# A change to a kernel

A Trainium2 kernel in Tile. Each change is traced through the code before it is run; then its result is given, and at the end why.

## The inputs

From the reference program:

~~~python
D_MODEL = 1024
BATCH = 1
SEQ = 256
DEPTH = 2
CHUNK = 64
D_FF = 2816
MIX_W = 256
N_BRANCH = 4
S5_GROUPS = 16
S5_GROUP_CH = MIX_W // S5_GROUPS
S5_STATE = 64
POOL_WINDOWS = (2, 4, 8, 16)
POOL_GROUP_CH = MIX_W // len(POOL_WINDOWS)
RW_HEAD = 64
RW_HEADS = MIX_W // RW_HEAD
RW_W_RANK = 64
RW_A_RANK = 64
RW_G_RANK = 128
RW_GN_EPS = 64e-5
CONV_W = 3
NORM_EPS = 1e-6
SPLIT_POINTS = tuple(MIX_W * i for i in range(1, 9))
IN_WIDTH = 8 * MIX_W + N_BRANCH * D_MODEL
kernel_name = 'hybrid_gated_s5_pool_rwkv7_shortconv_macaron'
~~~

The reference program's inputs, by name, type and shape:

~~~text
x: float32 [1, 256, 1024]
ffn1_norm: float32 [2, 1024]
ffn1_w_gate: float32 [2, 1024, 2816]
ffn1_w_up: float32 [2, 1024, 2816]
ffn1_w_down: float32 [2, 2816, 1024]
mix_norm: float32 [2, 1024]
w_in: float32 [2, 1024, 6144]
s5_lambda_re: float32 [2, 16, 64]
s5_lambda_im: float32 [2, 16, 64]
s5_log_dt: float32 [2, 16]
s5_b_re: float32 [2, 16, 64, 16]
s5_b_im: float32 [2, 16, 64, 16]
s5_c_re: float32 [2, 16, 16, 64]
s5_c_im: float32 [2, 16, 16, 64]
s5_d: float32 [2, 256]
s5_w_glu: float32 [2, 256, 256]
pool_w: float32 [2, 4, 64, 64]
pool_scale: float32 [2, 256]
rwkv_mu_rkv: float32 [2, 3, 256]
rwkv_mu_wag: float32 [2, 3, 1024]
rwkv_w0: float32 [2, 256]
rwkv_w1: float32 [2, 1024, 64]
rwkv_w2: float32 [2, 64, 256]
rwkv_a0: float32 [2, 256]
rwkv_a1: float32 [2, 1024, 64]
rwkv_a2: float32 [2, 64, 256]
rwkv_g1: float32 [2, 1024, 128]
rwkv_g2: float32 [2, 128, 256]
rwkv_k_k: float32 [2, 256]
rwkv_k_a: float32 [2, 256]
rwkv_r_k: float32 [2, 4, 64]
rwkv_ln_w: float32 [2, 256]
rwkv_ln_b: float32 [2, 256]
conv_w: float32 [2, 3, 256]
w_branch: float32 [2, 4, 256, 1024]
w_out: float32 [2, 1024, 1024]
ffn2_norm: float32 [2, 1024]
ffn2_w_gate: float32 [2, 1024, 2816]
ffn2_w_up: float32 [2, 1024, 2816]
ffn2_w_down: float32 [2, 2816, 1024]
final_norm: float32 [1024]
~~~

## The kernel

This version passes the check below. Parts that the changes do not touch are left out, as marked.

~~~python
import math
from contextlib import ExitStack
import concourse.bass as bass
import concourse.tile as tile
from concourse import mybir
from concourse._compat import with_exitstack
F32 = mybir.dt.float32
F32R = mybir.dt.float32r
BF16 = mybir.dt.bfloat16
AF = mybir.ActivationFunctionType
ALU = mybir.AluOpType
PSUM = bass.MemoryType.PSUM
DRAM = bass.MemoryType.DRAM
D = 1024
F = 2816
S = 256
L = 2
# ... lines 18 to 21 left out
C = 64
NCH = S // C
EM05 = math.exp(-0.5)
MAGIC = 12582912.0
CONST_COLS = {}
def _const_layout():
    off = 0
    for name, n in (("ident", 128), ("mask", 128), ("blkones", 128), ("blk2", 2), ("id64", 64),
                    ("lvl", 6 * 64), ("invc", 32), ("winv", 2), ("sgn", 1)):
        CONST_COLS[name] = (off, n)
        off += n
# ... lines 33 to 39 stand in the diff
NG = 4
def wA(n=1):
    return ("A", n, 0)
def wC(n=1):
    return ("C", n, 0)
def wB(n=0, banks=0):
    return ("B", n, banks)
class Flow:
    def __init__(self, nwp):
        self.steps = []
        self.units = []
        self.threads = []
        self.nwp = nwp
        self.now = -1
        self.phase = "A"
        self.banks = NB
    def step(self, fn, units=(), work=True):
        for u in units:
            if u not in self.units:
                self.units.append(u)
            u.last = len(self.steps)
        self.steps.append((fn, tuple(units), work))
    def spawn(self, gen):
        self.threads.append([None, gen])
        self._advance(self.threads[-1])
# ... lines 65 to 77 left out
                    continue
                ph, at, banks = th[0]
                if ph == phase and at <= self.now and banks <= self.banks:
                    self._advance(th)
                    again = True
    def _convert(self):
        while True:
            while self.nload < min(len(self.units), self.nconv + NRAW) and self.units[self.nload].can_load():
                self.units[self.nload].load()
                self.nload += 1
# ... lines 88 to 94 stand in the diff
    def run(self):
        self.nconv = self.nload = 0
        for self.pos, (fn, units, work) in enumerate(self.steps):
            if work:
                self.now += 1
                self._run("A")
                self._convert()
                self._run("C")
                for u in units:
                    assert self.units.index(u) < self.nconv
            fn()
            if work:
                self._run("B")
        while self.threads:
            self.now += 1
            self._run("A")
            self._run("C")
            self._run("B")
@with_exitstack
def trunk_kernel(ctx: ExitStack, tc: tile.TileContext, a, out, dbg=None):
    nc = tc.nc
    ve, sc, gp, pe = nc.vector, nc.scalar, nc.gpsimd, nc.tensor
    sp = nc.sync
    per = ctx.enter_context(tc.tile_pool(name="per", bufs=1))
    raw = ctx.enter_context(tc.tile_pool(name="raw", bufs=NRAW))
    wp = ctx.enter_context(tc.tile_pool(name="wp", bufs=NWP))
    scr = ctx.enter_context(tc.tile_pool(name="scr", bufs=1))
    small = ctx.enter_context(tc.tile_pool(name="small", bufs=2))
    dram = ctx.enter_context(tc.tile_pool(name="dram", bufs=1, space=DRAM))
    pa = ctx.enter_context(tc.tile_pool(name="pa", bufs=4, space=PSUM))
    pp = ctx.enter_context(tc.tile_pool(name="pp", bufs=NB, space=PSUM))
    ctx.enter_context(tc.manual_schedule())
    fl = Flow(NWP)
    spawn = fl.spawn
    cst = per.tile([128, NCONST], F32, name="cst")
    x = [per.tile([128, D], F32, name=f"x{t}") for t in range(2)]
    def cc(name):
        o, n = CONST_COLS[name]
        return cst[:, o:o + n]
# ... lines 134 to 144 stand in the diff
        return pp.tile([128, 512], F32, name=name, tag="pb")
    def free(n=1):
        fl.banks += n
        assert fl.banks <= NB
    def acc():
        return pa.tile([128, 512], F32, name="acc", tag="acc")
    def split(dh, dl, src):
        sc.activation(dh, src, AF.Copy)
        ve.tensor_tensor(out=dl, in0=src, in1=dh.bitcast(F32), op=ALU.subtract)
# ... lines 154 to 163 stand in the diff
            W, k0, nk, c0, n = self.spec
            self.r = raw.tile([128, nk, n], F32, name="raw", tag="raw")
            sp.dma_start(out=self.r,
                         in_=W[k0 * 128:(k0 + nk) * 128, c0:c0 + n].rearrange("(k p) f -> p k f", p=128))
        def convert(self):
# ... lines 169 to 175 stand in the diff
        pe.matmul(ps, lhsT=ll, rhs=wh, start=False, stop=last)
    def mmu(ps, lh, ll, u, ktot):
        for k in range(u.nk):
            kk = u.k0 + k
            mm3(ps, lh(kk), ll(kk), u.h[:, k], u.l[:, k], kk == 0, kk == ktot - 1)
    def transposes(b, src, nb):
# ... lines 182 to 262 stand in the diff
        def enter():
            fp = es.enter_context(tc.tile_pool(name=f"ffn{l}{which}", bufs=1))
# ... lines 265 to 284 stand in the diff
            transposes(b, hd, nk)
            yield wA(1)
            split(st["hh"][t][:, k0:k0 + nk], st["hl"][t][:, k0:k0 + nk],
                  b[:, :n].rearrange("p (a q) -> p a q", q=128))
            free()
        for c0 in range(0, F, 512):
            n = min(512, F - c0)
            P, sl = {}, {}
            def go(w, t, u, P=P, sl=sl, c0=c0, n=n):
                def f():
                    if (w, t) not in P:
                        P[w, t] = acc()
                    mmu(P[w, t][:, :n], lxh(t), lxl(t), u, 8)
                    if u.k0 + u.nk == 8:
                        spawn(act(t, P[w, t], n, sl) if w == 0 else hid(t, P[w, t], c0, n, sl))
# ... lines 300 to 341 stand in the diff
    LG = L * G
    s5t = {}
    def s5_discretise(tp):
        keep = ("ar", "ai", "cfr", "cfs", "m8", "c8", "s8")
        room = []
        for nm_, n_ in (("vb", 16), ("vt", 18), ("ca", 18)):
            big = tp.tile([128, n_, LG], F32, name="d_" + nm_, tag=nm_)
            room += [big[:, i] for i in range(n_)]
        def T(nm):
            if nm in keep:
                return per.tile([128, LG], F32, name="s5_" + nm, tag="s5_" + nm)
            return room.pop()
        lam = tp.tile([64, 2, ST], F32, name="lam")
# ... lines 355 to 358 left out
        gp.dma_start(out=ldt, in_=a["s5_log_dt"].rearrange("l g -> (l g)").partition_broadcast(128))
        two = T("two")
        gp.memset(two, 2.0)
        yield wB(10, 1)
        p = bank()
        pe.transpose(p[:, :64], lam.rearrange("q d p -> q (d p)"), ident[:64, :64])
        yield wA(1)
        lr, li = T("lr"), T("li")
        ve.tensor_copy(lr, p[:, 0:32])
        ve.tensor_copy(li, p[:, 32:64])
        free()
# ... lines 370 to 386 left out
        yield from exp_("dt", ldt, dt)
        lrdt, th = mul(T("lrdt"), lr, dt), mul(T("th"), li, dt)
        yield from exp_("mag", lrdt, mag)
        k, r = T("k"), T("r")
        ve.tensor_scalar(k, th, 1.0 / (2 * math.pi), MAGIC, op0=ALU.mult, op1=ALU.add)
# ... lines 392 to 397 left out
        ve.tensor_scalar(r, r, 0.25, None, op0=ALU.mult)
# ... lines 399 to 403 left out
        ve.scalar_tensor_tensor(out=s, in0=s, scalar=1.0, in1=r, op0=ALU.add, op1=ALU.mult)
# ... lines 405 to 408 left out
        ve.tensor_scalar(c, c, 1.0, None, op0=ALU.add)
# ... lines 410 to 414 left out
        for _ in range(2):
# ... lines 416 to 426 left out
        ve.scalar_tensor_tensor(out=pi, in0=li, scalar=-1.0, in1=inv, op0=ALU.mult, op1=ALU.mult)
# ... lines 428 to 442 left out
        for _ in range(3):
            double(s8, c8)
        s5t.update(ar=ar, ai=ai, cfr=cfr, cfs=cfs, m8=m8, c8=c8, s8=s8)
    def s5_prepare(l, tp):
# ... lines 447 to 461 left out
        for half, nm in ((0, "re"), (1, "im")):
# ... lines 463 to 466 left out
        for k_, nm in ((0, "re"), (1, "im"), (2, "re")):
# ... lines 468 to 502 left out
        gp.tensor_scalar(TS, TS, sgn, None, op0=ALU.mult)
# ... lines 504 to 525 left out
        sc.activation(X[:, 1], pCv[:, 1], AF.Copy)
        free()
        yield wA(24)
        for q in range(4):
            qs = slice(4 * q, 4 * q + 4)
            q2 = slice(4 * (q % 2), 4 * (q % 2) + 4)
            if q % 2 == 0:
                kp = tp.tile([16, 8, 128], F32, name="kp", tag="kp")
                LKt = tp.tile([128, 8, 8, GC], F32, name="LKt", tag="LKt")
                gp.memset(LKt, 0.0)
            vb = tp.tile([128, 4, GC, 8], F32, name="vb", tag="vb")
            vt = tp.tile([128, 4, GC, 9], F32, name="vt", tag="vt")
            ca = tp.tile([128, 4, GC, 9], F32, name="ca", tag="ca")
            for gq in range(4):
                g = 4 * q + gq
                s3 = [128, GC, 8]
                def pwr(t_):
                    return t_[:, g, 7::-1].unsqueeze(1).to_broadcast(s3)
                def bb(i):
                    return BB[:, i, g].unsqueeze(2).to_broadcast(s3)
# ... lines 546 to 548 left out
            for gq in range(4):
                g = 4 * q + gq
                s3 = [128, GC, 9]
                tp_(ca[:, gq], PR[:, g].unsqueeze(1).to_broadcast(s3), X[:, 0, g].unsqueeze(2).to_broadcast(s3))
                tp_(vt[:, gq], PIN[:, g].unsqueeze(1).to_broadcast(s3), X[:, 1, g].unsqueeze(2).to_broadcast(s3))
            tp_(ca, ca, vt, ALU.add)
            gp.tensor_copy(CA[:, qs], ca[:, :, :, 1:9])
            yield wB(10, 2)
            p = bank()
            for gq in range(4):
                pe.transpose(p[:, gq * 128:(gq + 1) * 128], vb[:, gq].rearrange("p h i -> p (h i)"), ident)
            p2 = bank()
# ... lines 561 to 566 left out
            sc.activation(LS[:, qs, 0:128], pv, AF.Copy)
            ve.tensor_copy(LS[:, qs, 128:192], pv[:, :, 0:64])
            ve.tensor_copy(kp[:, q2], p2[0:16].rearrange("p (g s) -> p g s", g=4))
            free(2)
            if q % 2 == 0:
                continue
            yield wA(2)
            for j in range(8):
                sp.dma_start(out=LKt[j::8, :, j:].rearrange("p g i h -> p g (i h)"), in_=kp[:, :, 0:128 - 16 * j])
                yield wA(1)
            yield wA(3)
# ... lines 578 to 584 stand in the diff
            return st["mp"].tile(shape, dt, name=nm, tag="e", bufs=NE)
        def ft(shape, nm):
            return st["mp"].tile(shape, F32, name=nm, tag="f", bufs=NF)
        def e2(nm):
# ... lines 589 to 595 stand in the diff
            spawn(pool())
# ... lines 597 to 620 stand in the diff
                        P[t] = acc()
                    mmu(P[t], lxh(t), lxl(t), u, 8)
# ... lines 623 to 683 stand in the diff
        Y = {}
        def ysplit(b, src):
            h, lo = et([128, 2, S], f"yh{b}", F32R), et([128, 2, S], f"yl{b}", F32R)
            split(h, lo, src)
            Y[b] = (h, lo)
        def dump(nm, src):
            if dbg is not None and l == 0:
                sp.dma_start(out=dbg[nm].rearrange("(j p) t -> p j t", p=128), in_=src)
        def rwkv():
            yield wA(1)
            om = small.tile([128, 6], F32, name="om")
            r0, _ = vrow["rwkv_mu_rkv"]
            gp.tensor_scalar(om, vec[:, r0 + 6 * l:r0 + 6 * l + 6], -1.0, 1.0, op0=ALU.mult, op1=ALU.add)
            lw = et([128, 2, MW], "lw")
            sp.dma_start(out=lw[0:64, 0], in_=a["rwkv_w2"][l])
            sp.dma_start(out=lw[64:128, 0], in_=a["rwkv_a2"][l])
            sp.dma_start(out=lw[:, 1], in_=a["rwkv_g2"][l])
            def tshift(ps, i, nm):
                z = e2(nm)
                for j in range(2):
                    sc.activation(z[:, j], ps[:, j], AF.Copy, scale=om[:, 2 * i + j:2 * i + j + 1])
                for j in range(2):
                    ve.scalar_tensor_tensor(out=z[:, j, 1:], in0=ps[:, j, :S - 1],
                                            scalar=col(l, "rwkv_mu_rkv", 2 * i + j),
                                            in1=z[:, j, 1:], op0=ALU.mult, op1=ALU.add)
                return z
            yield from until("r")
            yield wA(1)
            r_ = tshift(got["r"], 0, "r")
            free()
            yield wA(1)
            k_ = tshift(got["k"], 1, "k")
            free()
            kk, sq = e2("kk"), e2("sq")
            for j in range(2):
                ve.tensor_scalar(kk[:, j], k_[:, j], col(l, "rwkv_k_k", j), None, op0=ALU.mult)
            yield wA(1)
            sc.activation(sq, kk, AF.Square)
            yield wB(1, 1)
            sp_ = bank("ssq")
# ... lines 724 to 729 left out
            rn = small.tile([128, 8], F32, name="rn")
            ve.tensor_scalar(rn, sp_[:, 0:8], 1e-24, None, op0=ALU.max)
            free()
            gp.tensor_tensor(out=rn, in0=rn, in1=cmin, op=ALU.pow)
            yield wA(3)
            rx = et([128, 8, 64], "rx")
            ve.tensor_copy(rx, rn.unsqueeze(2).to_broadcast([128, 8, 64]))
            yield wB(1, 1)
            nb = bank("nb").rearrange("p (j t) -> p j t", j=2)
            for t in range(2):
                for j in range(2):
                    o = (2 * t + j) * 2
                    pe.matmul(nb[:, j, t * 128:(t + 1) * 128], lhsT=rx[:, o:o + 2].rearrange("p h s -> p (h s)"),
                              rhs=ident, start=True, stop=True)
            yield wA(1)
            tt(kk, nb, kk)
            free()
            yield from until("v")
# ... lines 748 to 760 stand in the diff
            sig, aa, gg = e2("sig"), e2("aa"), e2("gg")
            rows = (slice(0, 64), slice(64, 128), slice(0, 128))
            for i, (o_, nm) in enumerate(((sig, "rwkv_w0"), (aa, "rwkv_a0"), (gg, None))):
                yield wB(1, 1)
                p = bank("lr").rearrange("p (j t) -> p j t", j=2)
                for j in range(2):
                    pe.matmul(p[:, j], lhsT=lw[rows[i], i // 2, j * 128:(j + 1) * 128], rhs=z[rows[i], i // 2],
                              start=True, stop=True)
                yield wA(1)
                if nm:
                    for j in range(2):
                        sc.activation(o_[:, j], p[:, j], AF.Sigmoid, bias=col(l, nm, j))
                else:
                    sc.activation(o_, p, AF.Copy)
                free()
            L0 = ft([128, 2, 8, C], "L0")
            L1 = ft([128, 2, 8, C], "L1")
            v8 = lambda t_: t_.rearrange("p j (c t) -> p (j c) t", t=C)
# ... lines 779 to 781 left out
            tt(L0[:, 1], L0[:, 0], v8(sig), ALU.subtract)
            yield wA(1)
            ve.tensor_scalar(L1[:, 0], L0[:, 0], -1.0, None, op0=ALU.mult)
            tt(L1[:, 1], L0[:, 0, :, C - 1:C].to_broadcast([128, 8, C]), L0[:, 0], ALU.subtract)
            yield wA(1)
            for t_ in (L0, L1):
                sc.activation(t_, t_, AF.Exp, scale=-EM05)
            Pt, Pm, iP, PC = L0[:, 0], L0[:, 1], L1[:, 0], L1[:, 1]
            bvec, kp = e2("bvec"), e2("kp")
            for j in range(2):
                ve.tensor_scalar(kp[:, j], aa[:, j], -1.0, col(l, "rwkv_k_a", j), op0=ALU.add, op1=ALU.mult)
            ve.scalar_tensor_tensor(out=kp, in0=kp, scalar=1.0, in1=k_, op0=ALU.add, op1=ALU.mult)
            ve.scalar_tensor_tensor(out=bvec, in0=kk, scalar=-1.0, in1=aa, op0=ALU.mult, op1=ALU.mult)
            yield wA(1)
            DG = et([128, 8, C], "DG")
            id8 = cc("id64").unsqueeze(1).to_broadcast([128, 8, C])
            tt(DG, id8, Pt[:, :, C - 1:C].to_broadcast([128, 8, C]), eng=gp)
            rk = e2("rk")
            for j in range(2):
                ve.scalar_tensor_tensor(out=rk[:, j], in0=r_[:, j], scalar=col(l, "rwkv_r_k", j), in1=kp[:, j],
                                        op0=ALU.mult, op1=ALU.mult)
            W = st["mp"].tile([128, 4, 6, C], F32, name="W")
            KB2 = ft([128, 4, 4, C], "KB2")
            BK = ft([128, 4, 4, C], "BK")
            def me(t_):
                return t_.rearrange("p j (m e t) -> p (j m) e t", m=2, e=2)
            def mf(t_):
                return t_.rearrange("p (q e) t -> p q e t", e=2)
            tt(W[:, :, 0::4], me(kk), mf(Pm))
# ... lines 811 to 820 left out
            for h in range(4):
                yield wB(1 if h == 0 else 0, 1)
                j, e = h // 2, h % 2
                es = slice(64 * e, 64 * e + 64)
# ... lines 825 to 831 left out
                g_ = et([128, 4, 128], f"Gm{h}")
# ... lines 833 to 838 left out
            def lvl(i):
                Bl = et([128, 4, 2, C], "Bl")
                mk = cc("lvl")[:, i * 64:(i + 1) * 64].unsqueeze(1)
# ... lines 842 to 860 left out
            for j in range(2):
# ... lines 862 to 870 left out
                hs = slice(2 * j, 2 * j + 2)
# ... lines 872 to 912 left out
            for hp in range(2):
# ... lines 914 to 922 left out
                hs = slice(2 * hp, 2 * hp + 2)
# ... lines 924 to 933 left out
            for o in range(2):
# ... lines 935 to 937 left out
                for j in range(2):
                    for m in range(2):
                        for e in range(2):
                            h, c = 2 * j + e, 2 * m + o
                            es = slice(64 * e, 64 * e + 64)
# ... lines 943 to 950 left out
            for c in range(3):
                for h in range(4):
                    j, e = h // 2, h % 2
                    es = slice(64 * e, 64 * e + 64)
# ... lines 955 to 968 left out
            for c in range(1, 3):
                yield wB(0 if c > 1 else 1, 1)
                p = bank("zc").rearrange("p (j s) -> p j s", s=C)
                for h in range(4):
                    j, e = h // 2, h % 2
                    es = slice(64 * e, 64 * e + 64)
# ... lines 975 to 981 left out
            for e in range(2):
                es = slice(64 * e, 64 * e + 64)
# ... lines 984 to 1009 left out
            rs = small.tile([128, 8], F32, name="grs")
# ... lines 1011 to 1032 left out
        def s5():
            yield from until("ua")
            yield wA(1)
            pu = got["ua"]
# ... lines 1037 to 1095 left out
                ve.scalar_tensor_tensor(out=y5[:, j], in0=usf[:, j], scalar=col(l, "s5_d", j), in1=ysf[:, j],
                                        op0=ALU.mult, op1=ALU.add)
# ... lines 1098 to 1108 left out
            pg = bank("glu").rearrange("p (j t) -> p j t", j=2)
# ... lines 1110 to 1125 left out
        def pool():
            yield from until("ub")
            yield wA(1)
            ub = e2("ub")
# ... lines 1130 to 1141 left out
            for i, sft in enumerate((1, 2, 4, 8)):
                cur = e2("ws")
                j, e = i // 2, i % 2
                jj = slice(0 if i < 2 else 1, 2)
                es = slice(64 * e, 64 * e + 64)
                gp.tensor_copy(cur[:, jj, :sft], prev[:, jj, :sft])
                gp.tensor_tensor(out=cur[:, jj, sft:], in0=prev[:, jj, sft:], in1=prev[:, jj, :S - sft], op=ALU.add)
                gp.tensor_tensor(out=pl[es, j, :16], in0=cur[es, j, :16], in1=ic[es, j], op=ALU.mult)
                gp.tensor_scalar(pl[es, j, 16:], cur[es, j, 16:], wi[es, j:j + 1], None, op0=ALU.mult)
                prev = cur
            tt(pl, pl, ub, ALU.subtract, eng=gp)
            yield wB(10, 1)
            pp_ = bank("pool").rearrange("p (j t) -> p j t", j=2)
# ... lines 1155 to 1158 left out
            for j in range(2):
                sc.activation(yb[:, j], pp_[:, j], AF.Copy, scale=col(l, "pool_scale", j))
            free()
# ... lines 1162 to 1164 left out
        def conv():
            yield from until("z_in")
            yield wA(1)
            zin = e2("zin")
            sc.activation(zin, got["z_in"], AF.Copy)
            free()
            yield from until("bg")
            yield wA(1)
            bg = e2("bg")
            sc.activation(bg, got["bg"], AF.Copy)
            free()
            yield from until("cg")
            yield wA(1)
            zc = e2("zc")
            tt(zc, got["cg"], zin)
            free()
            yield wA(1)
            cv = e2("cv")
            for j in range(2):
                ve.tensor_scalar(cv[:, j], zc[:, j], col(l, "conv_w", 4 + j), None, op0=ALU.mult)
                for w in (1, 0):
                    ve.scalar_tensor_tensor(out=cv[:, j, 2 - w:], in0=zc[:, j, :S - 2 + w],
                                            scalar=col(l, "conv_w", 2 * w + j), in1=cv[:, j, 2 - w:],
                                            op0=ALU.mult, op1=ALU.add)
                yield wA(1)
            tt(cv, cv, bg)
            yield wA(1)
            ysplit(3, cv)
            dump("yd", cv)
        gts = {}
        mg = {}
        def gate_steps(b):
            for hf in range(2):
                P = {}
# ... lines 1199 to 1208 stand in the diff
                                P[t] = acc()
                            mmu(P[t], lxh(t), lxl(t), u, 8)
                            if u.k0 == 6:
                                spawn(ev(t, hf, P))
                        fl.step(f, [u])
        def merge(b, t, hf, p, first, lastb):
            yield wA(1)
            g_ = gts.pop((b, t, hf))
            if first:
                mg[t, hf] = st["mp"].tile([128, 512], F32, name=f"mg{t}{hf}", tag=f"mg{t}{hf}")
                tt(mg[t, hf], p, g_)
                return
            m_ = mg[t, hf]
            tt(g_, p, g_)
            if not lastb:
                tt(m_, m_, g_, ALU.add, eng=gp)
                return
            tt(m_, m_, g_, ALU.add)
            yield wB(1, 1)
            p = bank()
            transposes(p, m_, 4)
            yield wA(1)
# ... lines 1231 to 1252 stand in the diff
        branch_steps(1)
        gate_steps(0)
        branch_steps(0)
        gate_steps(2)
# ... lines 1257 to 1287 stand in the diff
        'rwkv_w1', 'rwkv_w2', 'rwkv_a0', 'rwkv_a1', 'rwkv_a2', 'rwkv_g1', 'rwkv_g2', 'rwkv_k_k',
        'rwkv_k_a', 'rwkv_r_k', 'rwkv_ln_w', 'rwkv_ln_b', 'conv_w', 'w_branch', 'w_out',
        'ffn2_norm', 'ffn2_w_gate', 'ffn2_w_up', 'ffn2_w_down', 'final_norm']
_OUTS = [((1, S, D), 'float32')]
def _constants():
    import numpy as np
    c = np.zeros((128, NCONST), np.float32)
    def put(name, v):
        o, n = CONST_COLS[name]
        c[:, o:o + n] = np.asarray(v, np.float32).reshape(128, n)
    p = np.arange(128)
    q = np.arange(64)
    put("ident", np.eye(128))
# ... lines 1301 to 1307 left out
    for i in range(6):
        n = 1 << i
        a_, b_ = s // n, q[None, :] // n
        lv.append((a_ // 2 == b_ // 2) & (a_ % 2 == 0) & (b_ % 2 == 1))
# ... lines 1312 to 1314 left out
    tt = np.arange(1, 17)
    for i, w in enumerate((2, 4, 8, 16)):
# ... lines 1317 to 1322 left out
def kernel(**inputs):
# ... lines 1324 to 1326 left out
    from concourse import mybir as _mybir
    from concourse.bass_utils import run_bass_kernel_spmd as _run
    nc = _bacc.Bacc("TRN2", target_bir_lowering=False, num_devices=1)
    arrays, args = {}, {}
    for name in _INS + ["const"]:
        v = _constants() if name == "const" else _np.ascontiguousarray(inputs[name])
        arrays[f"in_{name}_dram"] = v
        args[name] = nc.dram_tensor(f"in_{name}_dram", v.shape, _mybir.dt.from_np(v.dtype), kind="ExternalInput").ap()
    shape, dtype = _OUTS[0]
    o = nc.dram_tensor("out_0_dram", shape, _mybir.dt.from_np(_np.dtype(dtype)), kind="ExternalOutput").ap()
# ... lines 1337 to 1340 left out
~~~

## The check

Each version is built for the chip and then run in the instruction-level simulator with its race detector on. The run must end, and the outputs must be finite and agree with the reference within bounds. A version can fail by a data race, a semaphore race, a deadlock, NaN or inf, wrong values, a read of memory that it has not written, or a refusal by the build. The simulator fills memory that was never written with NaN and refuses most reads of bytes that still belong to an earlier tile. Tile gives a tile its slot at its first write; tiles of one tag take their slots in the order in which the code first writes them, while other ready work may be reordered; a deadlock over slots is found when the kernel is built.

## Change 1, to the kernel above

~~~diff
--- before.py
+++ after.py
@@ -33,7 +33,7 @@
     return off
 NCONST = _const_layout()
 NRAW = 4
-NWP = 5
+NWP = 6
 NE = 20
 NF = 4
 NB = 4
@@ -88,7 +88,7 @@
             if self.nconv == self.nload:
                 return
             u = self.units[self.nconv]
-            if u.w + sum(v.w for v in self.units[:self.nconv] if v.last >= self.pos) > self.nwp:
+            if 1 + sum(v.last >= self.pos for v in self.units[:self.nconv]) > self.nwp:
                 return
             u.convert()
             self.nconv += 1
@@ -134,11 +134,10 @@
     ident = cc("ident")
     sgn = cc("sgn")
     cmin = per.tile([128, 8], F32, name="cmin")
-    XO = 4
-    xh = per.tile([128, 8, S + XO], F32R, name="xh")
-    xl = per.tile([128, 8, S + XO], F32R, name="xl")
+    xh = per.tile([128, 8, S], F32R, name="xh")
+    xl = per.tile([128, 8, S], F32R, name="xl")
     def xs(tl, t):
-        return tl[:, :, XO + t * 128:XO + (t + 1) * 128]
+        return tl[:, :, t * 128:(t + 1) * 128]
     def bank(name="pb"):
         assert fl.banks > 0
         fl.banks -= 1
@@ -154,10 +153,9 @@
     def tt(o, i0, i1, op=ALU.mult, eng=ve):
         eng.tensor_tensor(out=o, in0=i0, in1=i1, op=op)
     class Unit:
-        w = 1
-        def __init__(self, W, k0, nk, c0, n):
+        def __init__(self, W, k0, nk, c0, n, gain=None):
             self.spec = (W, k0, nk, c0, n)
-            self.k0, self.nk = k0, nk
+            self.k0, self.nk, self.gain = k0, nk, gain
         def can_load(self):
             return True
         def load(self):
@@ -169,7 +167,14 @@
             W, k0, nk, c0, n = self.spec
             self.h = wp.tile([128, nk, n], F32R, name="wh", tag="wh")
             self.l = wp.tile([128, nk, n], F32R, name="wl", tag="wl")
-            split(self.h, self.l, self.r)
+            if self.gain is None:
+                split(self.h, self.l, self.r)
+                return
+            for k in range(nk):
+                g_ = gcol(*self.gain, k0 + k)
+                sc.activation(self.h[:, k], self.r[:, k], AF.Copy, scale=g_)
+                ve.scalar_tensor_tensor(out=self.l[:, k], in0=self.r[:, k], scalar=g_,
+                                        in1=self.h[:, k].bitcast(F32), op0=ALU.mult, op1=ALU.subtract)
     def mm3(ps, lh, ll, wh, wl, first, last):
         pe.matmul(ps, lhsT=lh, rhs=wh, start=first, stop=False)
         pe.matmul(ps, lhsT=lh, rhs=wl, start=False, stop=False)
@@ -182,81 +187,76 @@
         for j in range(nb):
             pe.transpose(b[:, j * 128:(j + 1) * 128], src[:, j * 128:(j + 1) * 128], ident)
     def lxh(t):
-        return lambda k: xh[:, k, XO + t * 128:XO + (t + 1) * 128]
+        return lambda k: xh[:, k, t * 128:(t + 1) * 128]
     def lxl(t):
-        return lambda k: xl[:, k, XO + t * 128:XO + (t + 1) * 128]
-    gbt = {}
-    def gload(row):
-        gbt["cur"] = scr.tile([128, D], F32, name="gb", tag="gb")
-        sp.dma_start(out=gbt["cur"], in_=row.partition_broadcast(128))
-    def gload_later(row, n=6):
-        yield wA(n)
-        gload(row)
-    def norm_parts(t, P, scale, final=False):
-        ss = small.tile([128, 2], F32, name="ss")
-        rs = small.tile([128, 1], F32, name="rs")
-        for hf in range(2):
-            hs = slice(hf * 512, (hf + 1) * 512)
-            if P is not None:
-                yield wC(1 + hf)
-                if scale == 1.0:
-                    tt(x[t][:, hs], P[hf], x[t][:, hs], ALU.add)
-                else:
-                    ve.scalar_tensor_tensor(out=x[t][:, hs], in0=P[hf], scalar=scale, in1=x[t][:, hs],
-                                            op0=ALU.mult, op1=ALU.add)
-            junk = scr.tile([128, 512], BF16, name="junk", tag="junk")
-            sc.activation(junk, x[t][:, hs], AF.Square, scale=1.0 / math.sqrt(D), accum_out=ss[:, hf:hf + 1])
+        return lambda k: xl[:, k, t * 128:(t + 1) * 128]
+    rstd = {}
+    def square_sum(t, hf, ss):
+        junk = scr.tile([128, 512], BF16, name="junk", tag="junk")
+        sc.activation(junk, x[t][:, hf * 512:(hf + 1) * 512], AF.Square, scale=1.0 / math.sqrt(D),
+                      accum_out=ss[:, hf:hf + 1])
+    def rsqrt_mean(t, ss):
+        rs = small.tile([128, 1], F32, name=f"rs{t}", tag=f"rs{t}")
         gp.tensor_scalar(rs, ss[:, 0:1], ss[:, 1:2], 1e-6, op0=ALU.add, op1=ALU.add)
         gp.tensor_tensor(out=rs, in0=rs, in1=cmin[:, 0:1], op=ALU.pow)
-        xn = scr.tile([128, D], F32, name="xn", tag="xn")
-        def scaled(hf):
-            hs = slice(hf * 512, (hf + 1) * 512)
-            ve.scalar_tensor_tensor(out=xn[:, hs], in0=x[t][:, hs], scalar=rs, in1=gbt["cur"][:, hs],
+        rstd[t] = rs
+    def update(t, hf, p, scale):
+        xx = x[t][:, hf * 512:(hf + 1) * 512]
+        if scale == 1.0:
+            tt(xx, p, xx, ALU.add)
+        else:
+            ve.scalar_tensor_tensor(out=xx, in0=p, scalar=scale, in1=xx, op0=ALU.mult, op1=ALU.add)
+    def next_input(t, hf, p, scale, ss):
+        if p is not None:
+            yield wC(1)
+            update(t, hf, p, scale)
+        yield wB(0, 1)
+        b = bank()
+        transposes(b, x[t][:, hf * 512:(hf + 1) * 512], 4)
+        yield wC(1)
+        split(xs(xh, t)[:, 4 * hf:4 * hf + 4], xs(xl, t)[:, 4 * hf:4 * hf + 4], b.rearrange("p (a q) -> p a q", q=128))
+        free()
+        yield wA(1)
+        square_sum(t, hf, ss)
+        if hf:
+            rsqrt_mean(t, ss)
+    fin = {}
+    def last_norm(t, hf, p, scale, ss):
+        yield wC(1)
+        update(t, hf, p, scale)
+        square_sum(t, hf, ss)
+        if not hf:
+            return
+        rsqrt_mean(t, ss)
+        for h in range(2):
+            hs = slice(h * 512, (h + 1) * 512)
+            xn = fin["pool"].tile([128, 512], F32, name="xn", tag="xn", bufs=4)
+            ve.scalar_tensor_tensor(out=xn, in0=x[t][:, hs], scalar=rstd[t], in1=fin["gb"][:, hs],
                                     op0=ALU.mult, op1=ALU.mult)
-        if final:
-            for hf in range(2):
-                hs = slice(hf * 512, (hf + 1) * 512)
-                scaled(hf)
-                (sp if hf else nc.scalar).dma_start(out=out[0, t * 128:(t + 1) * 128, hs], in_=xn[:, hs])
-            return
-        yield wC(2)
-        for hf in range(2):
-            scaled(hf)
-            yield wB(0, 1)
-            b = bank()
-            transposes(b, xn[:, hf * 512:(hf + 1) * 512], 4)
-            yield wC(1)
-            split(xs(xh, t)[:, 4 * hf:4 * hf + 4], xs(xl, t)[:, 4 * hf:4 * hf + 4], b.rearrange("p (a q) -> p a q", q=128))
-            free()
+            (sp if h else nc.scalar).dma_start(out=out[0, t * 128:(t + 1) * 128, hs], in_=xn)
     def later(n, gen):
         yield wA(n)
         yield from gen
     def down(W, nk, lh, ll, scale, final=False):
         P = {}
+        ss = {}
         def go(t, hf, u):
             def f():
                 if (t, hf) not in P:
                     P[t, hf] = acc()
+                    if t not in ss:
+                        ss[t] = small.tile([128, 2], F32, name=f"ss{t}", tag=f"ss{t}")
                 mmu(P[t, hf], lh(t), ll(t), u, nk)
-                if hf == 0 and u.k0 + u.nk == nk:
-                    spawn(norm_parts(t, (P[t, 0], P[t, 1]) if (t, 1) in P else None, scale, final))
+                if u.k0 + u.nk == nk:
+                    spawn((last_norm if final else next_input)(t, hf, P[t, hf], scale, ss[t]))
             fl.step(f, [u])
-        def mk(k0, hf):
-            return Unit(W, k0, 2, hf * 512, 512)
-        U = [mk(0, 0), mk(0, 1)]
-        for t in range(2):
-            for hf in range(2):
-                go(t, hf, U[hf])
-        for k0 in range(2, nk - 4, 2):
-            for hf in range(2):
-                u = mk(k0, hf)
-                for t in range(2):
-                    go(t, hf, u)
-        U = [(hf, mk(k0, hf)) for hf in range(2) for k0 in (nk - 4, nk - 2)]
-        for t in range(2):
-            for hf, u in U:
+        order = [(k0, hf) for k0 in range(0, nk - 4, 2) for hf in range(2)]
+        order += [(k0, hf) for hf in range(2) for k0 in (nk - 4, nk - 2)]
+        for k0, hf in order:
+            u = Unit(W, k0, 2, hf * 512, 512)
+            for t in range(2):
                 go(t, hf, u)
-    def ffn(l, which, grow, final=False, extra=None):
+    def ffn(l, which, final=False, extra=None, first=None):
         Wg, Wu, Wd = (a[f"ffn{which}_w_{n}"][l] for n in ("gate", "up", "down"))
         st = {}
         es = ExitStack()
@@ -265,20 +265,29 @@
             st["fp"] = fp
             st["hh"] = [fp.tile([128, F // 128, 128], F32R, name=f"hh{t}") for t in range(2)]
             st["hl"] = [fp.tile([128, F // 128, 128], F32R, name=f"hl{t}") for t in range(2)]
-            spawn(gload_later(grow, 12))
+            if final:
+                fin["pool"] = fp
+                fin["gb"] = fp.tile([128, D], F32, name="gb")
+                sp.dma_start(out=fin["gb"], in_=a["final_norm"].partition_broadcast(128))
+            if first:
+                first(fp)
             if extra:
                 spawn(extra(fp))
         fl.step(enter, work=False)
+        if first:
+            for _ in range(4):
+                fl.step(lambda: None)
         def act(t, pg, n, sl):
             yield wA(1)
             sg = st["fp"].tile([128, 512], F32, name="sg", tag="sg", bufs=2)
-            sc.activation(sg[:, :n], pg[:, :n], AF.Silu)
+            sc.activation(sg[:, :n], pg[:, :n], AF.Silu, scale=rstd[t])
             sl[t] = sg
         def hid(t, pu, c0, n, sl):
             yield wA(1)
             sg = sl[t]
             hd = st["fp"].tile([128, 512], F32, name="hd", tag="hd", bufs=2)
-            tt(hd[:, :n], pu[:, :n], sg[:, :n])
+            ve.scalar_tensor_tensor(out=hd[:, :n], in0=pu[:, :n], scalar=rstd[t], in1=sg[:, :n],
+                                    op0=ALU.mult, op1=ALU.mult)
             k0, nk = c0 // 128, n // 128
             yield wB(1, 1)
             b = bank()
@@ -300,42 +309,46 @@
                 fl.step(f, [u])
             for w, W in enumerate((Wg, Wu)):
                 nk = 1024 // n
-                U = [Unit(W, k0, nk, c0, n) for k0 in range(0, 8, nk)]
-                if c0 == 0 and w == 0:
+                for k0 in range(0, 8, nk):
+                    u = Unit(W, k0, nk, c0, n, (f"ffn{which}_norm", l))
                     for t in range(2):
-                        for u in U:
-                            go(w, t, u)
+                        go(w, t, u)
+        down(Wd, F // 128, lambda t: (lambda k: st["hh"][t][:, k]), lambda t: (lambda k: st["hl"][t][:, k]), 0.5, final)
+        if final:
+            fin["close"] = es.close
+        else:
+            fl.step(es.close, work=False)
+    vec = per.tile([128, 156], F32, name="vec")
+    vrow = {}
+    def load_vecs(tp):
+        vr = tp.tile([128, 2, 128], F32, name="vr")
+        names = [("ffn1_norm", 8), ("mix_norm", 8), ("ffn2_norm", 8)], \
+            [("rwkv_mu_wag", 24), ("rwkv_mu_rkv", 6), ("rwkv_w0", 2), ("rwkv_a0", 2), ("rwkv_k_k", 2),
+             ("rwkv_k_a", 2), ("rwkv_r_k", 2), ("rwkv_ln_w", 2), ("rwkv_ln_b", 2), ("s5_d", 2),
+             ("pool_scale", 2), ("conv_w", 6)]
+        base = 0
+        for i, group in enumerate(names):
+            r = 0
+            for name, n in group:
+                ap = a[name]
+                if name == "rwkv_r_k":
+                    ap = ap.rearrange("l h d -> l (h d)")
+                if len(ap.shape) == 3:
+                    ap = ap.rearrange("l i (k p) -> (l i k) p", p=128)
                 else:
-                    for u in U:
-                        for t in range(2):
-                            go(w, t, u)
-        down(Wd, F // 128, lambda t: (lambda k: st["hh"][t][:, k]), lambda t: (lambda k: st["hl"][t][:, k]), 0.5, final)
-        fl.step(es.close, work=False)
-    NV = 108
-    vec = per.tile([128, NV], F32, name="vec")
-    vrow = {}
-    def load_vecs():
-        vr = scr.tile([128, 128], F32, name="vr", tag="vr")
-        r = 0
-        for name, n in (("rwkv_mu_wag", 24), ("rwkv_mu_rkv", 6), ("rwkv_w0", 2), ("rwkv_a0", 2),
-                        ("rwkv_k_k", 2), ("rwkv_k_a", 2), ("rwkv_r_k", 2), ("rwkv_ln_w", 2),
-                        ("rwkv_ln_b", 2), ("s5_d", 2), ("pool_scale", 2), ("conv_w", 6)):
-            ap = a[name]
-            if name == "rwkv_r_k":
-                ap = ap.rearrange("l h d -> l (h d)")
-            if len(ap.shape) == 3:
-                ap = ap.rearrange("l i (k p) -> (l i k) p", p=128)
-            else:
-                ap = ap.rearrange("l (k p) -> (l k) p", p=128)
-            gp.dma_start(out=vr[r:r + 2 * n], in_=ap)
-            vrow[name] = (r, n)
-            r += 2 * n
-        yield wB(6, 1)
-        p = bank()
-        pe.transpose(p[:, :NV], vr[:NV], ident[:NV, :NV])
-        yield wA(1)
-        ve.tensor_copy(vec, p[:, :NV])
-        free()
+                    ap = ap.rearrange("l (k p) -> (l k) p", p=128)
+                (gp if i else sp).dma_start(out=vr[r:r + 2 * n, i], in_=ap)
+                vrow[name] = (base + r, n)
+                r += 2 * n
+            yield wB(0 if i == 0 else 8, 1)
+            p = bank()
+            pe.transpose(p[:, :r], vr[:r, i], ident[:r, :r])
+            yield wA(1)
+            ve.tensor_copy(vec[:, base:base + r], p[:, :r])
+            free()
+            base += r
+    def gcol(name, l, k):
+        return col(l, name, k)
     def col(l, name, i=0):
         r, n = vrow[name]
         return vec[:, r + l * n + i:r + l * n + i + 1]
@@ -578,7 +591,7 @@
             for h_ in range(2):
                 gp.tensor_copy(LK[:, 4 * (q - 1 + h_):4 * (q + h_)],
                                LKt[:, 4 * h_:4 * h_ + 4].rearrange("p g i h -> p g h i"))
-    def mixer(l, grow):
+    def mixer(l):
         es_ = ExitStack()
         st = {}
         def et(shape, nm, dt=F32):
@@ -589,7 +602,13 @@
             return et([128, 2, S], nm)
         def enter():
             st["mp"] = es_.enter_context(tc.tile_pool(name=f"mix{l}", bufs=1))
-            spawn(gload_later(grow, 12))
+            mu1 = small.tile([128, 2, 24], F32, name="mu1")
+            rm, rg = vrow["rwkv_mu_wag"][0] + 24 * l, vrow["mix_norm"][0] + 8 * l
+            mu3, mu1v = vec[:, rm:rm + 24].rearrange("p (i k) -> p i k", i=3), mu1.rearrange("p v (i k) -> p v i k", i=3)
+            g3 = vec[:, rg:rg + 8].unsqueeze(1).to_broadcast([128, 3, 8])
+            tt(mu1v[:, 1], mu3, g3, eng=gp)
+            tt(mu1v[:, 0], g3, mu1v[:, 1], ALU.subtract, eng=gp)
+            st["mu1"] = mu1
             spawn(rwkv())
             spawn(conv())
             spawn(s5())
@@ -597,24 +616,26 @@
         fl.step(enter, work=False)
         Win = a["w_in"][l]
         got = {}
-        def cols(c0, names, first=False):
+        def tm_evac(P, t, ev):
+            ev[t] = et([128, 512], "tm")
+            sc.activation(ev[t], P[t], AF.Copy, scale=rstd[t])
+        def to_channels(ev, q, name):
+            b = bank(name).rearrange("p (j t) -> p j t", j=2)
+            for t in range(2):
+                for j in range(2):
+                    pe.transpose(b[:, j, t * 128:(t + 1) * 128], ev[t][:, (2 * q + j) * 128:(2 * q + j + 1) * 128], ident)
+            got[name] = b
+        def cols(names, mk):
             P = {}
             ev = {}
             def tm(t):
                 yield wA(1)
-                if "tm" not in ev:
-                    ev["tm"] = scr.tile([128, 2, 512], F32, name="tm", tag="xn")
-                sc.activation(ev["tm"][:, t], P[t], AF.Copy)
+                tm_evac(P, t, ev)
                 if t == 0:
                     return
                 for q in range(2):
                     yield wB(1 - q, 1)
-                    b = bank("colT").rearrange("p (j t) -> p j t", j=2)
-                    for t_ in range(2):
-                        for j in range(2):
-                            pe.transpose(b[:, j, t_ * 128:(t_ + 1) * 128],
-                                         ev["tm"][:, t_, (2 * q + j) * 128:(2 * q + j + 1) * 128], ident)
-                    got[names[q]] = b
+                    to_channels(ev, q, names[q])
             def go(t, u):
                 def f():
                     if t not in P:
@@ -623,61 +644,34 @@
                     if u.k0 == 6:
                         spawn(tm(t))
                 fl.step(f, [u])
-            U = [Unit(Win, k0, 2, c0, 512) for k0 in range(0, 8, 2)]
-            if first:
+            for k0 in range(0, 8, 2):
+                u = mk(k0)
                 for t in range(2):
-                    for u in U:
-                        go(t, u)
-            else:
-                for u in U:
-                    for t in range(2):
-                        go(t, u)
+                    go(t, u)
+        def win(c0):
+            return lambda k0: Unit(Win, k0, 2, c0, 512, ("mix_norm", l))
         class LowRank:
-            w = 2
-            def __init__(self, kk0):
-                self.kk0 = kk0
+            nk = 2
+            def __init__(self, k0):
+                self.k0 = k0
             def can_load(self):
-                return "mp" in st
+                return "mu1" in st
             def load(self):
-                kk0 = self.kk0
-                rm, _ = vrow["rwkv_mu_wag"]
-                rw = raw.tile([128, 4, 256], F32, name="lraw", tag="raw")
+                k0 = self.k0
+                rw = raw.tile([128, 2, 256], F32, name="lraw", tag="raw")
                 for nm, c0, n in (("w1", 0, 64), ("a1", 64, 64), ("g1", 128, 128)):
                     sp.dma_start(out=rw[:, :, c0:c0 + n],
-                                 in_=a[f"rwkv_{nm}"][l][kk0 * 128:(kk0 + 4) * 128].rearrange("(k p) f -> p k f", p=128))
-                self.A, self.B = ft([128, 4, 256], "lA"), ft([128, 4, 256], "lB")
-                for i, (c0, n) in enumerate(((0, 64), (64, 64), (128, 128))):
-                    m_ = vec[:, rm + 24 * l + 8 * i + kk0:rm + 24 * l + 8 * i + kk0 + 4]
-                    tt(self.B[:, :, c0:c0 + n], rw[:, :, c0:c0 + n], m_.unsqueeze(2).to_broadcast([128, 4, n]), eng=gp)
-                tt(self.A, rw, self.B, ALU.subtract, eng=gp)
+                                 in_=a[f"rwkv_{nm}"][l][k0 * 128:(k0 + 2) * 128].rearrange("(k p) f -> p k f", p=128))
+                self.r = ft([128, 2, 512], "lr")
+                for v in range(2):
+                    for i, (c0, n) in enumerate(((0, 64), (64, 64), (128, 128))):
+                        m_ = st["mu1"][:, v, 8 * i + k0:8 * i + k0 + 2]
+                        tt(self.r[:, :, 256 * v + c0:256 * v + c0 + n], rw[:, :, c0:c0 + n],
+                           m_.unsqueeze(2).to_broadcast([128, 2, n]), eng=gp)
             def convert(self):
-                self.parts = []
-                for w in (self.A, self.B):
-                    h = wp.tile([128, 4, 256], F32R, name="wh", tag="wh")
-                    lo = wp.tile([128, 4, 256], F32R, name="wl", tag="wl")
-                    split(h, lo, w)
-                    self.parts.append((h, lo))
-        def lowrank():
-            zp = {}
-            for kk0 in range(0, 8, 4):
-                u = LowRank(kk0)
-                for k in range(4):
-                    def f(u=u, k=k):
-                        kk = u.kk0 + k
-                        for rt in range(2):
-                            if rt not in zp:
-                                zp[rt] = acc()
-                            for v, (h, lo) in enumerate(u.parts):
-                                o = XO - v
-                                mvh, mvl = xh[:, kk, o:o + S], xl[:, kk, o:o + S]
-                                wh, wl = h[:, k, rt * 128:(rt + 1) * 128], lo[:, k, rt * 128:(rt + 1) * 128]
-                                zz = zp[rt][:, :S]
-                                pe.matmul(zz, lhsT=wh, rhs=mvh, start=kk == 0 and v == 0, stop=False)
-                                pe.matmul(zz, lhsT=wl, rhs=mvh, start=False, stop=False)
-                                pe.matmul(zz, lhsT=wh, rhs=mvl, start=False, stop=kk == 7 and v == 1)
-                        if kk == 7:
-                            got["z"] = [zp[0][:, :S], zp[1][:, :S]]
-                    fl.step(f, [u])
+                self.h = wp.tile([128, 2, 512], F32R, name="wh", tag="wh")
+                self.l = wp.tile([128, 2, 512], F32R, name="wl", tag="wl")
+                split(self.h, self.l, self.r)
         def until(name):
             while name not in got:
                 yield wA(1)
@@ -748,13 +742,18 @@
             yield wA(1)
             v_ = tshift(got["v"], 2, "v")
             free()
-            yield from until("z")
+            yield from until("zA")
             yield wA(1)
             z = e2("z")
-            zps = got["z"]
-            sc.activation(z[0:64, 0], zps[0][0:64], AF.Tanh)
-            sc.activation(z[64:128, 0], zps[0][64:128], AF.Copy)
-            sc.activation(z[:, 1], zps[1], AF.Sigmoid)
+            sc.activation(z, got["zA"], AF.Copy)
+            free()
+            yield from until("zB")
+            yield wA(1)
+            tt(z[:, :, 1:], got["zB"][:, :, :S - 1], z[:, :, 1:], ALU.add)
+            free()
+            yield wA(1)
+            sc.activation(z[0:64, 0], z[0:64, 0], AF.Tanh)
+            sc.activation(z[:, 1], z[:, 1], AF.Sigmoid)
             scm = et([128, 8 * C], "scm")
             gp.memset(scm, 1.0)
             gp.memset(scm[:, 0::C], 0.0)
@@ -1199,10 +1198,10 @@
                 def ev(t, hf, P):
                     yield wA(1)
                     g_ = st["mp"].tile([128, 512], F32, name="gate", tag="gate", bufs=NG)
-                    sc.activation(g_, P[t], AF.Sigmoid)
+                    sc.activation(g_, P[t], AF.Sigmoid, scale=rstd[t])
                     gts[b, t, hf] = g_
                 for k0 in range(0, 8, 2):
-                    u = Unit(Win, k0, 2, 2048 + b * D + hf * 512, 512)
+                    u = Unit(Win, k0, 2, 2048 + b * D + hf * 512, 512, ("mix_norm", l))
                     for t in range(2):
                         def f(t=t, u=u, hf=hf, P=P):
                             if t not in P:
@@ -1231,22 +1230,22 @@
             split(xs(xh, t)[:, 4 * hf:4 * hf + 4], xs(xl, t)[:, 4 * hf:4 * hf + 4], p.rearrange("p (a q) -> p a q", q=128))
             free()
         def branch_steps(b, first=False, lastb=False):
-            U = [Unit(a["w_branch"][l, b], 0, 2, hf * 512, 512) for hf in range(2)]
-            for t in range(2):
-                for hf in range(2):
-                    def f(t=t, hf=hf):
+            for hf in range(2):
+                u = Unit(a["w_branch"][l, b], 0, 2, hf * 512, 512)
+                for t in range(2):
+                    def f(t=t, hf=hf, u=u):
                         assert b in Y, (l, b)
                         yh, yl = Y[b]
                         ts_ = slice(t * 128, (t + 1) * 128)
                         p = acc()
-                        mmu(p, lambda k: yh[:, k, ts_], lambda k: yl[:, k, ts_], U[hf], 2)
+                        mmu(p, lambda k: yh[:, k, ts_], lambda k: yl[:, k, ts_], u, 2)
                         spawn(merge(b, t, hf, p, first, lastb))
-                    fl.step(f, [U[hf]])
-        cols(512, ("r", "k"), first=True)
-        cols(1024, ("v", "z_in"))
-        lowrank()
-        cols(1536, ("bg", "cg"))
-        cols(0, ("ua", "ub"))
+                    fl.step(f, [u])
+        cols(("r", "k"), win(512))
+        cols(("v", "z_in"), win(1024))
+        cols(("zA", "zB"), LowRank)
+        cols(("bg", "cg"), win(1536))
+        cols(("ua", "ub"), win(0))
         gate_steps(3)
         branch_steps(3, first=True)
         gate_steps(1)
@@ -1257,31 +1256,24 @@
         branch_steps(2, lastb=True)
         down(a["w_out"][l], 8, lxh, lxl, 1.0)
         fl.step(es_.close, work=False)
-    gbt["cur"] = scr.tile([128, D], F32, name="gb", tag="gb")
     sp.dma_start(out=x[0], in_=a["x"][0, 0:128])
-    nc.scalar.dma_start(out=gbt["cur"], in_=a["ffn1_norm"][0].partition_broadcast(128))
     io, i_n = CONST_COLS["ident"]
-    gp.dma_start(out=cst[:, :i_n], in_=a["const"][:, :i_n])
-    sp.dma_start(out=x[1], in_=a["x"][0, 128:256])
+    nc.scalar.dma_start(out=cst[:, :i_n], in_=a["const"][:, :i_n])
     gp.memset(cmin, -0.5)
-    for t_ in (xh, xl):
-        gp.memset(t_.bitcast(F32)[:, :, 0:XO], 0.0)
-    gp.dma_start(out=cst[:, i_n:], in_=a["const"][:, i_n:])
-    def start():
-        spawn(norm_parts(0, None, 1.0))
-        spawn(later(3, norm_parts(1, None, 1.0)))
-        spawn(load_vecs())
-    fl.step(start, work=False)
-    for _ in range(8):
-        fl.step(lambda: None)
+    def start(fp):
+        spawn(load_vecs(fp))
+        sp.dma_start(out=x[1], in_=a["x"][0, 128:256])
+        nc.scalar.dma_start(out=cst[:, i_n:], in_=a["const"][:, i_n:])
+        for t in range(2):
+            ss = small.tile([128, 2], F32, name=f"ss{t}", tag=f"ss{t}")
+            for hf in range(2):
+                spawn(next_input(t, hf, None, 1.0, ss))
     for l in range(L):
-        ffn(l, 1, a["mix_norm"][l], extra=lambda fp, l=l: s5_prepare(l, fp))
-        mixer(l, a["ffn2_norm"][l])
-        if l + 1 < L:
-            ffn(l, 2, a["ffn1_norm"][l + 1])
-        else:
-            ffn(l, 2, a["final_norm"], final=True)
+        ffn(l, 1, extra=lambda fp, l=l: s5_prepare(l, fp), first=None if l else start)
+        mixer(l)
+        ffn(l, 2, final=l + 1 == L)
     fl.run()
+    fin["close"]()
 _INS = ['x', 'ffn1_norm', 'ffn1_w_gate', 'ffn1_w_up', 'ffn1_w_down', 'mix_norm', 'w_in',
         's5_lambda_re', 's5_lambda_im', 's5_log_dt', 's5_b_re', 's5_b_im', 's5_c_re', 's5_c_im',
         's5_d', 's5_w_glu', 'pool_w', 'pool_scale', 'rwkv_mu_rkv', 'rwkv_mu_wag', 'rwkv_w0',
~~~

### Trace

1. Hunks in order.
- `NWP` goes 5→6, and the budget test in `_convert` counts one slot per unit.
- `xh`/`xl` lose the `XO` pad.
- `Unit` gains `gain`, and its `convert` reads `gcol(...)`, a column of `vec`.
- `norm_parts` becomes `next_input`/`last_norm`; `rstd[t]`, `ss{t}` and `rs{t}` are new in `small`. `gb` and `xn` move to the ffn pool.
- `down` gets a new unit order.
- `enter` calls `first(fp)`, then four dummy steps follow.
- `act`/`hid` scale by `rstd[t]`.
- `vec` widens to 156 columns, and `load_vecs` works in two groups with `vr` in the ffn pool.
- The mixer gets `mu1`, `tm` tiles of tag `e`, and `LowRank` as a token-major unit (`zA`, `zB`).
- The gates scale by `rstd[t]`, and branches are ordered by half.
- The startup is rewritten and the final pool is closed after `run`.

2. Algebra. Raw x is split, the weights carry the gain, and the evacuation multiplies by rstd per token (per partition in token-major form). `hid` forms `(pu*rstd)*sg` with `sg = Silu(pg*rstd)`, which matches the norm. For the low rank, `mu1[:,1] = mu*g` and `mu1[:,0] = g - mu*g`. The 512 columns of `lr` are variant 0, then variant 1, each ordered w, a, g. `to_channels` with q=0 takes columns 0:256, so `zA` is the current token and `zB` the shifted one. `tt(z[:, :, 1:], got["zB"][:, :, :S - 1], ...)` shifts by one, and token 0 gets nothing, as the zero pad did. `aa` rows 64..127 keep a plain copy. Values agree.

3. Width of `vec`. Group 0 has 3·8·2 = 48 rows. Group 1 has 24+6+2·8+2+6 = 54, times 2 = 108. The sum is 156, and both row counts are at most 128. Closed by `vec = per.tile([128, 156], ...)`.

4. Is `xh` overwritten while `down` on `w_out` still reads it? With nk=8 the order is k0=0 and 2 for both halves, then hf0 with k0=4,6, then hf1 with k0=4,6, each for t=0,1. Number the last step 0. Half 0 ends at -5 (t=0) and -4 (t=1). `next_input` updates in C at +1, transposes in B of that step, and splits in C one step later, so at -3 and -2. That writes k 0..3, and the remaining hf1 steps read only 4..7. Half 1 ends at -1 and 0, with splits at +1 and +2. The following consumer reads k=0,1 at +1 and +2, and reaches k=4 at +5. Every new value is emitted before its first read, and old reads precede the overwrites. The last step's rsqrt comes at A of +3, before the first evacuation near +8.

5. Does the branch merge reach `xh` before `w_out` reads it? The last branch step is 0. Its merge goes A+1, B+2, A+3. Half 0 of t=1 ran at -2, so its split is at +1, in A, before the step's own matmul. Half 1 lands by +3, and k0=4 is read at +9. Closed.

6. Space. Two more `wp` tiles cost 8 KiB per partition. `gb` and `xn` in `scr` return 8 KiB, `vr` 512 bytes. The pad returns 256 bytes, `vec` takes 192. The mixer's `lr` is 4 KiB, like `L0` in tag `f`. The `tm` tile is 2 KiB, like the `e2` tiles in tag `e`. Ten more `tm` tiles rotate through `NE = 20` slots; the full live set is partly in left-out lines, so it is not decided here.

7. Operand legality. `scale=g_` is a `[128,1]` fp32 column, which the Trainium skill's ScalarE page allows as a per-partition pointer. `hid` has one PSUM tensor input and one from SBUF, within the VectorE limit of one PSUM tensor. GpSimd ops on `mu1`, `rw` and `vec` touch only SBUF.

8. Who writes `vec` before the first converted unit reads it? `pos` 0 is `enter`, with `work=False`, so `run` calls only `fn()`. That calls `start`, which spawns `load_vecs` with `now = -1`. The generator issues the group 0 DMAs, fills `vrow` for `ffn1_norm`, and stops at `yield wB(0 if i == 0 else 8, 1)`. Nothing has written `vec`. No key error hides this, since `vrow` already has the name.

9. `pos` 1 is the first dummy step and counts as work: `self.now += 1` gives 0, then `self._run("A")`. The thread waits in phase B, and the printed test `ph == phase and at <= self.now` does not admit it. Then `self._convert()` runs: `nload` goes 0→4 because `can_load` returns True. The budget test for unit 0 is `1 + 0 > 6`, false, so `u.convert()` is called. Up to six units pass it in this same call, all belonging to the first `Wg`/`Wu` pieces with gain `("ffn1_norm", 0)`.

10. Each convert executes `g_ = gcol(*self.gain, k0 + k)` and `sc.activation(self.h[:, k], ..., scale=g_)`. These read `vec` columns at this point in the trace. The transpose for `vec` comes only in `_run("B")` of this step, and `ve.tensor_copy(vec[:, base:base + r], ...)` after `yield wA(1)`, in A of `now` = 1. Can the four dummy steps delay the conversion? They delay only the matmuls; `_convert` runs in every work step, the first included. Could the body of `_advance` (left out) carry the thread past a B yield at once? The printed lines show phases entered only through `_run`, so that is not assumed.

11. The previous startup had the same early conversion, but its `split` read only the raw tile. Nothing there needed `vec`. The new read is a true dependency placed ahead of its writer in the trace; dependency tracking then sees a write after a read, and cannot make the scale wait for a later copy.

12. Weighing. The data flow in `down`, the mixer and the merge holds up. The certain fault on the printed lines is the first conversions reading `vec`, which no instruction has yet written. It is met at the first ScalarE convert, before any matmul, so the unwritten read should be reported ahead of NaN in an output. The remaining doubt is the left-out `_advance` body. The forecast is a read of unwritten memory.

Verdict before the run: it reads memory that it has not written, or goes out of bounds (chance of passing: 32 in 100).

### Result

The version read memory that it had not written, or went out of bounds.

~~~text
RuntimeError: Attempt to read data for sbuf tensor vec_86 (id: 12) accessed memory that's uninitialized
~~~

## Trying a fix

Steps 8 to 10 already found this. The tensor `vec_86` is the tile `vec`: the first `_convert`, at `now` = 0, reads its `ffn1_norm` columns as `scale=g_` before `ve.tensor_copy` has written them. Group 0 must be written while `start` runs.

~~~diff
--- before.py
+++ after.py
@@ -341,8 +341,10 @@
                 vrow[name] = (base + r, n)
                 r += 2 * n
-            yield wB(0 if i == 0 else 8, 1)
+            if i:
+                yield wB(8, 1)
             p = bank()
             pe.transpose(p[:, :r], vr[:r, i], ident[:r, :r])
-            yield wA(1)
+            if i:
+                yield wA(1)
             ve.tensor_copy(vec[:, base:base + r], p[:, :r])
             free()
~~~

`spawn` advances `load_vecs` to its first yield, so group 0 is loaded, transposed, copied and its bank freed before any `_convert`. All four banks are free then, and `ident` is already being loaded. Group 1 likely comes two steps earlier, well ahead of the mixer. The build had passed, so space and slots fit. The main risk is a later fault in the rewritten mixer, hidden so far by the early stop. Chance of passing: 83 in 100.

The patched version passed the check.

The run confirms that the order was the fault and that group 0, traced inside `start`, cures it; the patched version was not run on a chip. "Group 0 must be written while `start` runs" is too strong: a conversion held back until the copy has been emitted would do. How `spawn` advances, and group 1's two steps, rest on the left-out `_advance`. No part of the change is given up, and the patch alters no conversion.

## Why change 1 failed

The deciding rule is that dependencies follow the traced order, so nothing makes a read wait for a writer emitted later. The rule comes from how the code is traced; the run agrees. Before the change no `convert` read `vec`. The one reader reached through `_convert` was `LowRank.load`, and its `can_load` held it back until the mixer was entered, long after the startup, so the order of `_convert` and `_run("B")` in the first steps did not matter.

A chip would be harmed (not run): no line orders the copy before the read, so the weights could be scaled by whatever SBUF held.

The trace in hindsight. Steps 8, 9 and 10 decided it, and they hold.

Step 4 says "Every new value is emitted before its first read". That is a claim about `xh` and `w_out`; recounted, -5, -4, -3, -2, +1 and +2 are right. The fault at startup was in `vec`, not in `xh`, whose first matmul waits behind the four dummy steps.

Step 6 says "Ten more `tm` tiles": five `cols` calls with two tiles each give ten, and the old `tm` was one tile of tag `xn` per call, so ten more in tag `e` is right. The budget of tag `e`, left open there, is closed by the patched version, which keeps those tiles and passes.

Step 10 rested on the left-out `_advance`; the message bears its reading out.

To carry over. When a weight conversion begins to read a table built at run time by a deferred generator, check that the write of the table is emitted before the first conversion: compare their steps, and within one step their phases. A name published before the write of its data is emitted proves nothing about the data.
